# A change to a kernel

A Trainium2 kernel in Tile. Each change is traced through the code before it is run; then its result is given, and at the end why.

## The inputs

From the reference program:

~~~python
D_MODEL = 1024
BATCH = 1
SEQ = 512
DEPTH = 2
DEC_BATCH = 1
DEC_SEQ = 1024
PAST_LEN = 128
N_MIXERS = 2
N_A_LAYERS = (DEPTH + 1) // 2
N_B_LAYERS = DEPTH // 2
A_HEADS = 8
A_Q_LORA = 384
A_KV_LORA = 256
A_NOPE = 128
A_ROPE = 64
A_V = 128
A_WIDTH = A_HEADS * A_V
A_IN = A_Q_LORA + A_KV_LORA + A_ROPE + A_WIDTH
ROPE_THETA = 10000.0
Q_BLOCK = 128
B_WIDTH = 2 * D_MODEL
B_GROUPS = 8
B_GROUP_DIM = B_WIDTH // B_GROUPS
B_CHUNK = 128
B_IN = 3 * B_WIDTH
RMS_EPS = 1e-6
LN_EPS = 1e-5
kernel_name = "hybrid_mla_gmlp_encoder"
_first_inputs = setup_inputs
_narrow_inputs = setup_inputs
~~~

The reference program's inputs, by name, type and shape:

~~~text
x_prompt: float32 [1, 512, 1024]
x_sample: float32 [1, 1024, 1024]
norm_g: float32 [2, 1024]
final_g: float32 [1024]
a_w_in: float32 [1, 1024, 1728]
a_q_norm: float32 [1, 384]
a_kv_norm: float32 [1, 256]
a_w_q_up: float32 [1, 384, 1536]
a_w_kv_up: float32 [1, 256, 2048]
a_w_out: float32 [1, 1024, 1024]
b_w_in: float32 [1, 1024, 6144]
b_ln_g: float32 [1, 2048]
b_ln_b: float32 [1, 2048]
b_w_s: float32 [1, 8, 128, 128]
b_b_s: float32 [1, 8, 128]
b_w_out: float32 [1, 2048, 1024]
~~~

## The kernel

This version passes the check below. Parts that the changes do not touch are left out, as marked.

~~~python
from contextlib import ExitStack
import numpy as np
import concourse.bass as bass
import concourse.tile as tile
from concourse import mybir
from concourse.masks import make_identity
F32 = mybir.dt.float32
F32R = mybir.dt.float32r
AF = mybir.ActivationFunctionType
ALU = mybir.AluOpType
AX = mybir.AxisListType
D = 1024
KD = D // 128
TP, TS = 512, 1024
HEADS = 8
SCALE = float((128 + 64) ** -0.5)
RMS_EPS = 1e-6
LN_EPS = 1e-5
# ... lines 19 to 24 stand in the diff
        self.pos = {k: i for i, k in enumerate(order)}
        self.raw, self.parts = {}, {}
        self.n_dma = self.n_split = 0
# ... lines 28 to 36 stand in the diff
        hi = self.pool.tile([128, 1024], F32R, tag="w_hi", bufs=3, name="w_hi")
        lo = self.pool.tile([128, 1024], F32R, tag="w_lo", bufs=3, name="w_lo")
        self.nc.scalar.copy(hi[:, :n], raw[:, :n])
        self.nc.vector.tensor_tensor(
            out=lo[:, :n], in0=raw[:, :n], in1=hi[:, :n].bitcast(F32), op=ALU.subtract)
        self.parts[self.order[i]] = hi, lo
    def reach(self, keys):
        last = max([self.pos[k] for k in keys], default=-1)
        if last < 0:
            return
        n = len(self.order)
        while self.n_split < min(last + 1 + self.ahead, n) or (
                self.n_dma < min(last + 1 + self.dma_ahead, n)):
            if self.n_dma < n and self.n_dma - self.n_split < 3 and (
                    self.n_dma < last + 1 + self.dma_ahead):
                self._load(self.n_dma)
                self.n_dma += 1
            elif self.n_split < min(last + 1 + self.ahead, n):
# ... lines 55 to 58 left out
    def get(self, key):
        return self.parts[key]
def trunk_kernel(tc, A):
    nc = tc.nc
    pe, act, dve, pool_e = nc.tensor, nc.scalar, nc.vector, nc.gpsimd
    es = ExitStack()
    opened = {}
    def open_pool(name, side="left", **kw):
        es_p = ExitStack()
        p = es_p.enter_context(tc.tile_pool(
            name=name, bufs=1, side=side, reuse_waits="tile", **kw))
        opened[name] = es_p
        return p
    def close_pool(name):
        opened.pop(name).close()
    srcs = {}
    for i in range(14):
        srcs["wa", i] = A["wa"][i]
    for h in range(HEADS):
        srcs["wh", h] = A["wh"][h]
# ... lines 79 to 90 stand in the diff
    prog = []
    def step(fn, *keys):
# ... lines 93 to 99 stand in the diff
        return st["tp"].tile([128, C], dtype, tag="tmp", bufs=5, name=name)
    def mm3(out, terms):
        n = len(terms)
        for i, (lh, ll, rh, rl) in enumerate(terms):
            pe.matmul(out, lh, rh, start=(i == 0), stop=False)
            pe.matmul(out, lh, rl, start=False, stop=False)
            pe.matmul(out, ll, rh, start=False, stop=(i == n - 1))
    def split(hi, lo, src):
        act.copy(hi, src)
        dve.tensor_tensor(out=lo, in0=src, in1=hi.bitcast(F32), op=ALU.subtract)
    def ident4():
        return st["ident"].unsqueeze(1).to_broadcast([128, 4, 128])
    def v4(t):
        return t.rearrange("p (a b) -> p a b", a=4)
    def token_pow(ms, n_feat, eps, n=4):
        dve.tensor_scalar(out=ms[:, :n], in0=ms[:, :n], scalar1=1.0 / n_feat, scalar2=eps,
                          op0=ALU.mult, op1=ALU.add)
        r = st["tp"].tile([128, 4], F32, tag="rstd", bufs=4, name="rstd")
        pool_e.tensor_tensor(out=r[:, :n], in0=ms[:, :n], in1=st["mhalf"][:, :n], op=ALU.pow)
# ... lines 119 to 125 left out
    def ones_mm(parts):
        ps = mm_tile("ps_n")
        pe.matmul(ps, st["onesr"], parts[0], start=True, stop=False)
        pe.matmul(ps, st["onesr"], parts[1], start=False, stop=True)
        return ps
    def norm_r(parts, n_feat, eps=RMS_EPS):
        ps = ones_mm(parts)
        dg = tmp("dg")
# ... lines 134 to 137 left out
    def norm_d(r):
        dg = tmp("dg")
        dve.tensor_tensor(out=v4(dg), in0=ident4(), in1=r.unsqueeze(2).to_broadcast([128, 4, 128]),
                          op=ALU.mult)
        return split_tmp(dg)
    def rstd_of(acc, n_feat, eps=RMS_EPS):
        ps = mm_tile("ps_st")
# ... lines 145 to 149 left out
    def bcast_rstd(r):
        ps = mm_tile("ps_bc")
        for j in range(4):
            pe.matmul(ps[:, ksl(j)], r[:, j:j + 1].to_broadcast([128, 128]),
                      st["ident"], start=True, stop=True)
        return ps
    def sq_acc(acc, src, first, on_dve=False):
        if first:
            s = acc
        elif st["acc_n"] == 4:
            s = st["ap"].tile([128, C], F32, tag="sq", bufs=2, name="sq")
        else:
            s = tmp("sq")
        if on_dve:
            dve.tensor_tensor(out=s, in0=src, in1=src, op=ALU.mult)
        else:
            act.activation(out=s, in_=src, func=AF.Square)
        if not first:
            pool_e.tensor_tensor(out=acc, in0=acc, in1=s, op=ALU.add)
    def vec(i):
        return st["vec"][:, i:i + 1]
    def new_acc():
# ... lines 172 to 178 stand in the diff
        st["ident"] = const.tile([128, 128], F32, name="ident")
        make_identity(nc, st["ident"])
        ones = tmp("ones")
        dve.memset(ones[:, :128], 1.0)
        st["onesr"] = const.tile([128, 128], F32R, name="onesr")
# ... lines 184 to 191 stand in the diff
        act.copy(st["mhalf"], st["mhalf"])
        for g in range(3):
            for k in range(KD):
                st["x1d", g, k] = st["dram"].tile([128, C], F32, name=f"x1_{g}_{k}")
    step(setup)
    def xsrc(b, k, c):
        return A["x" + b][k][:, c * C:(c + 1) * C]
    def ksl(k):
        return slice(k * 128, (k + 1) * 128)
    class AIn:
        def __init__(self, b, n_ch):
            self.b, self.n_ch = b, n_ch
        def open_in(self, side):
            st["ip", self.b] = st["ap"] = open_pool("in" + self.b, side=side)
            st["acc_n"] = 2 * self.n_ch
            for c in range(self.n_ch):
                st["acc", self.b, c] = new_acc()
        def load_split(self, k, c, sq_on_dve=False):
# ... lines 210 to 213 left out
            hi = ip.tile([128, C], F32R, name=f"h_hi{k}_{c}")
            lo = ip.tile([128, C], F32R, name=f"h_lo{k}_{c}")
# ... lines 216 to 229 left out
        def stats2(self, c):
            if self.b == "s":
                bc = bcast_rstd(st.pop(("r0", self.b, c)))
            else:
                bc = ones_mm(st.pop(("n1", self.b, c)))
# ... lines 235 to 237 left out
        def mm(self, f, c):
            wh, wl = st["W"].get(("wa", f))
# ... lines 240 to 242 left out
        def evac(self, f, c):
            b, n_ch = self.b, self.n_ch
            ps = st.pop(("aps", b, f, c))
            rbc = st["rbc", b, c]
            cc = slice(c * C, (c + 1) * C)
            if f < 5:
                if c == 0:
                    st["raw", b, f] = st["gp", b].tile(
                        [128, n_ch * C], F32, tag="g", bufs=8, name="raw")
                raw = st["raw", b, f][:, cc]
                dve.tensor_tensor(out=raw, in0=ps, in1=rbc, op=ALU.mult)
                first = f in (0, 3)
# ... lines 255 to 257 left out
            elif f == 5:
# ... lines 259 to 270 left out
                if c == 0:
                    for nm in ("krh", "krl"):
                        st[nm, b] = st["krp", b].tile([128, n_ch * C], F32R, name=nm)
# ... lines 274 to 289 left out
        def lat2(self, kv, c):
            b = self.b
            bc = (bcast_rstd if b == "s" else ones_mm)(st.pop(("l1", b, kv, c)))
            cc = slice(c * C, (c + 1) * C)
            for f in (3, 4) if kv else (0, 1, 2):
                raw = st["raw", b, f][:, cc]
# ... lines 296 to 300 left out
                hi, lo = st["lat", b, f]
                split(hi[:, cc], lo[:, cc], raw)
    def a_in_s():
        a = AIn("s", 2)
        def begin():
# ... lines 306 to 309 left out
            W = st["W"]
# ... lines 311 to 315 left out
        def mm_part(f, c, ks):
            wh, wl = st["w0"][f]
            ps = st["aps", "s", f, c]
            for k in ks:
                hh, hl = st["h", "s", k, c]
# ... lines 321 to 323 left out
        def k_step(k, c):
            def fn():
                if c == 0:
                    raw = st["W"].pool.tile([128, 384], F32, tag="w_raw", bufs=3, name="w0raw")
                    nc.sync.dma_start(out=raw, in_=A["wa0"][k])
                a.load_split(k, c, sq_on_dve=(c == 0))
                if c == 0:
                    for f in range(3):
                        split(st["w0"][f][0][:, ksl(k)], st["w0"][f][1][:, ksl(k)], raw[:, ksl(f)])
                if c == 1 and k == 0:
                    t = [big_tile(), big_tile()]
                    for f in range(3):
                        st["aps", "s", f, 1] = t[f // 2][:, (f % 2) * C:(f % 2 + 1) * C]
                if c == 0 or k < 4:
                    for f in range(3):
                        mm_part(f, c, [k])
                elif k == 7:
                    for f in range(3):
                        mm_part(f, c, range(4, 8))
# ... lines 343 to 353 left out
        extra = {
# ... lines 355 to 378 left out
        prep = [begin] + [lambda k=k: a.load_split(k, 0) for k in range(KD)]
# ... lines 380 to 384 left out
        extra = {
            0: [lambda: a.stats1(0)],
            2: [lambda: a.stats2(0), begin2] + [lambda f=f: a.evac(f, 0) for f in range(2)],
            5: [lambda: a.lat0(0, 0)],
            6: [lambda: a.lat1(0, 0)],
            7: [lambda: a.lat0(1, 0)],
# ... lines 391 to 393 left out
        steps = []
# ... lines 395 to 402 left out
    def attention(b, n_ch):
        T = n_ch * C
# ... lines 405 to 412 left out
            def fn():
                wh, wl = st["W"].get(("wh", h))
                ps = mm_tile()
                cc = slice(c * C, (c + 1) * C)
                mm3(ps, [(wh[:, ksl(3 + k)], wl[:, ksl(3 + k)],
                          st["lat", b, 3 + k][0][:, cc], st["lat", b, 3 + k][1][:, cc])
                         for k in range(2)])
                if c == 0:
                    st["k", h] = [st["at", b].tile([128, T], F32R, tag="k" + x, bufs=2, name="k" + x)
                                  for x in "hl"]
                split(st["k", h][0][:, cc], st["k", h][1][:, cc], ps)
            return fn, ("wh", h)
        def p_q(h, c):
            def fn():
                wh, wl = st["W"].get(("wh", h))
                ps = mm_tile()
                cc = slice(c * C, (c + 1) * C)
                mm3(ps, [(wh[:, ksl(k)], wl[:, ksl(k)],
                          st["lat", b, k][0][:, cc], st["lat", b, k][1][:, cc])
                         for k in range(3)])
                st["q", h, c] = [st["at", b].tile([128, C], F32R, tag="q" + x, bufs=2, name="q" + x)
                                 for x in "hl"]
                split(st["q", h, c][0], st["q", h, c][1], ps)
# ... lines 436 to 457 left out
                    t = st["at", b].tile([128, C], F32R, tag="qr", bufs=2 + n_ch, name="qr")
# ... lines 459 to 464 left out
        def p_v(p, i):
            def fn():
                wh, wl = st["W"].get(("wp", p))
                ps = mm_tile()
                for e in range(2):
                    tt = ksl(2 * i + e)
                    mm3(ps[:, e * 256:(e + 1) * 256],
                        [(st["lat", b, 3 + k][0][:, tt], st["lat", b, 3 + k][1][:, tt],
                          wh[:, 384 + k * 256:640 + k * 256], wl[:, 384 + k * 256:640 + k * 256])
                         for k in range(2)])
                t = [st["at", b].tile([128, 2, 256], F32R, tag=f"v{x}{i}", bufs=1, name="v" + x)
                     for x in "hl"]
                split(t[0].rearrange("p a b -> p (a b)"), t[1].rearrange("p a b -> p (a b)"), ps)
                st["v", p, i] = t
            return fn, ("wp", p)
        def scores(i):
            h, blk = divmod(i, nb)
# ... lines 482 to 496 left out
        def softmax1(i):
            s = st["s", i]
            sm = st["at", b].tile([128, 4, ns], F32, tag="sm", bufs=4, name="sm")
# ... lines 500 to 503 left out
            pt = st["at", b].tile([128, ns, T], F32, tag="p", bufs=2, name="p")
# ... lines 505 to 508 left out
        def softmax2(i):
            pt, sm = st["p", i]
# ... lines 511 to 523 left out
        def transp_evac(i):
            for j2, ps in enumerate(st.pop(("pst", i))):
                hf, e = (j2, i % 2) if n_ch == 2 else (0, j2)
                if e == 0:
                    st["pt", hf] = [st["at", b].tile([128, 4, 256], F32R, tag=f"pt{x}{hf}", bufs=1,
                                                     name="pt" + x) for x in "hl"]
                hi, lo = (t[:, :, ksl(e)] for t in st["pt", hf])
                split(hi, lo, ps.rearrange("p (a b) -> p a b", a=4))
        def pv(ci):
# ... lines 533 to 544 left out
        first = [(begin,)] + [p_k(0, c) for c in range(n_ch)] + [p_q(0, 0)] + p_qr(0, 0)
# ... lines 546 to 617 left out
    class AOut:
        def __init__(self, b, n_ch, g0):
            self.b, self.n_ch, self.g0 = b, n_ch, g0
        def split_go(self, h, c):
            t = [st["go_pool"].tile([128, C], F32R, name=f"go{x}{h}") for x in "hl"]
            cc = slice(c * C, (c + 1) * C)
            split(t[0], t[1], st["gate", self.b, h][:, cc])
            st["go", self.b, h, c] = t
        def out(self, f, c):
            g = self.g0 + c
            x = tmp("x")
            nc.sync.dma_start(out=x, in_=xsrc(self.b, f, c))
            wh, wl = st["W"].get(("wao", f))
            ps = mm_tile()
            mm3(ps, [(wh[:, ksl(k)], wl[:, ksl(k)], *st["go", self.b, k, c]) for k in range(KD)])
            dve.tensor_tensor(out=x, in0=ps, in1=x, op=ALU.add)
            nc.sync.dma_start(out=st["x1d", g, f], in_=x)
            if f == 0:
                st["acc1", g] = new_acc()
            sq_acc(st["acc1", g], x, f == 0)
        def stats0(self, c):
            g = self.g0 + c
            st["n1", g] = split_tmp(st.pop(("acc1", g)))
# ... lines 641 to 660 stand in the diff
            for j in range(8):
                d = 8 * i + j
                o = ksl(j // 2)
# ... lines 664 to 772 stand in the diff
            st["fr"] = norm_d(norm_r(st.pop("f0"), D))
        def fin2():
            scale_out(ones_mm(st.pop("fr")), slice(0, C))
        def scale_out(bc, o):
            for f in range(KD):
                y = st["y", f // 4][:, f % 4, o]
                dve.scalar_tensor_tensor(out=y, in0=y, scalar=vec(V_FG + f), in1=bc,
                                         op0=ALU.mult, op1=ALU.mult)
                nc.sync.dma_start(out=A["y"][f][:, g * C + o.start:g * C + o.stop], in_=y)
        def half_norm(hf, sq):
            ps = mm_tile("ps_st")
            for j in range(2):
                js = ksl(2 * hf + j)
                pe.matmul(ps[:, j:j + 1], st["acc2", g][:, js], st["one"][:, 0:1],
                          start=True, stop=False)
                pe.matmul(ps[:, j:j + 1], sq[:, ksl(j)], st["one"][:, 0:1], start=False, stop=True)
            ms = ms_tile()
            dve.tensor_copy(ms[:, 0:2], ps[:, 0:2])
            st["hr"] = token_pow(ms, D, RMS_EPS, 2)
        def half_scale(hf):
            r = st.pop("hr")
            ps = mm_tile("ps_bc")
# ... lines 795 to 809 stand in the diff
                pe.matmul(ps, wh[:, ksl(kk)], sh, start=(k == 0), stop=False)
                pe.matmul(ps, wh[:, ksl(kk)], sl, start=False, stop=False)
# ... lines 812 to 820 stand in the diff
                    sq_acc(st["acc2", g], y, f == 0)
# ... lines 822 to 828 stand in the diff
                else:
# ... lines 830 to 846 stand in the diff
        return fin0, fin1, fin2
    def steps(lst):
        for s in lst:
            step(*s)
    a_in_s()
    first_s, main_s = attention("s", 2)
    first_p, main_p = attention("p", 1)
    steps(first_s)
    prep_p, mm_p = a_in_p(first_p)
    weave = [(57 + (0 if i == 0 else min(1 + (i - 1) * 6 // 8, 7)), f) for i, f in enumerate(prep_p)]
    main_s(weave, [mm_p[0], mm_p[2]])
    steps(mm_p[1:2] + mm_p[3:])
    out_s, out_p = AOut("s", 2, 0), AOut("p", 1, 2)
    def open_out0():
        close_pool("inp")
        st["go_pool"] = st["ap"] = open_pool("outs0", side="right")
        st["acc_n"] = 2
# ... lines 864 to 866 left out
    def open_out1():
        close_pool("latp")
        st["op"] = open_pool("outp")
        st["go_pool"] = open_pool("outs1")
    step(open_out1)
    for h in range(KD):
        step(lambda h=h: out_s.split_go(h, 1))
    for f in range(KD):
# ... lines 875 to 878 left out
                step(lambda: out_s.stats0(0)) if c == 0 else step(lambda: out_s.stats(0))
            if f == 2 and c == 0:
                step(lambda: st.update(go_pool=st["op"]))
            if f > 1 and c or f > 5:
                step(lambda i=(f - 2 if c else f): out_p.split_go(i, 0))
    def end_out_s():
# ... lines 885 to 891 stand in the diff
            step(lambda: out_s.stats0(1))
# ... lines 893 to 927 stand in the diff
            pass
    seq, live = [], []
    inst = {}
    prog2 = []
    for keys, fn in prog:
        ks = []
        for k in keys:
            if k not in live:
                live.append(k)
                if len(live) > 4:
                    live.pop(0)
                inst[k] = inst.get(k, -1) + 1
                seq.append((k, inst[k]))
            ks.append((k, inst[k]))
        prog2.append((ks, fn))
    order = seq
    for k, i in seq:
        srcs[k, i] = srcs[k]
    for keys, fn in prog2:
        if "W" in st:
            W = st["W"]
# ... lines 949 to 963 left out
def _layout(I):
    def kp(w):
        return w.reshape(-1, 128, w.shape[-1]).transpose(1, 0, 2)
    def flat(a):
        return a.reshape(a.shape[:-2] + (-1,))
    A = {}
    A["xs"] = I["x_sample"][0].T.reshape(KD, 128, TS)
    A["xp"] = I["x_prompt"][0].T.reshape(KD, 128, TP)
    wi = I["a_w_in"][0]
    kr = wi[:, 640:704]
    wi = np.concatenate([wi[:, :640], kr, kr, wi[:, 704:]], 1)
    A["wa0"] = np.ascontiguousarray(kp(wi[:, :384]).transpose(1, 0, 2))
    A["wa"] = np.stack([flat(kp(wi[:, f * 128:(f + 1) * 128])) for f in range(14)])
    wq = I["a_w_q_up"][0].reshape(384, HEADS, 192)
    wkv = I["a_w_kv_up"][0].reshape(256, HEADS, 256)
    A["wh"] = np.stack([np.concatenate([flat(kp(wq[:, h, :128])), flat(kp(wkv[:, h, :128]))], -1)
                        for h in range(HEADS)])
    A["wp"] = np.stack([np.concatenate(
        [flat(kp(wq[:, 2 * p:2 * p + 2, 128:].reshape(384, 128))),
         flat(kp(wkv[:, 2 * p:2 * p + 2, 128:].reshape(256, 256)))], -1)
        for p in range(HEADS // 2)])
# ... lines 985 to 995 stand in the diff
        for f in range(8)])
    A["wst"] = I["b_w_s"][0].transpose(2, 0, 1)
    A["bs"] = I["b_b_s"][0].reshape(1, 1024)
    A["vec"] = np.concatenate([v.reshape(-1, 128).T for v in (
        I["norm_g"][0], I["norm_g"][1], I["final_g"], I["a_q_norm"][0], I["a_kv_norm"][0],
        I["b_ln_g"][0], I["b_ln_b"][0])], 1)
    A["cos"], A["sin"] = _tables()
    return {k: np.ascontiguousarray(v) for k, v in A.items()}
def kernel(**inputs):
    import concourse.bacc as bacc
    from concourse.bass_utils import run_bass_kernel_spmd
    arrays = _layout({k: np.asarray(v) for k, v in inputs.items()})
    nc = bacc.Bacc("TRN2", target_bir_lowering=False, num_devices=1)
    A = {k: nc.dram_tensor(k, a.shape, mybir.dt.from_np(a.dtype), kind="ExternalInput").ap()
         for k, a in arrays.items()}
    A["y"] = nc.dram_tensor("y", (KD, 128, TS + TP), F32, kind="ExternalOutput").ap()
    with tile.TileContext(nc) as tc:
        trunk_kernel(tc, A)
# ... lines 1014 to 1016 left out
~~~

## The check

Each version is built for the chip and then run in the instruction-level simulator with its race detector on. The run must end, and the outputs must be finite and agree with the reference within bounds. A version can fail by a data race, a semaphore race, a deadlock, NaN or inf, wrong values, a read of memory that it has not written, or a refusal by the build. The simulator fills memory that was never written with NaN and refuses most reads of bytes that still belong to an earlier tile. Tile gives a tile its slot at its first write; tiles of one tag take their slots in the order in which the code first writes them, while other ready work may be reordered; a deadlock over slots is found when the kernel is built. The race detector takes semaphore waits and drains, with what follows from them, as order. Queue order serves between TensorE's matmuls and transposes, except in the row-tile case below; on another engine it does not order a compute instruction's write after an earlier compute instruction's read, whatever the distance. It also counts as data races, when nothing orders them, two engines on one PSUM bank and 32-partition quadrant, reads included; two matmuls from different row tiles of one tiling mode into one bank and quadrant; and two Pool instructions in which different Q7 cores both read or both write the same 16 partitions, the cores being counted from each operand's start partition. A wait on an engine's compute instruction covers its earlier compute instructions. Most reads of SBUF or PSUM bytes last written under another tensor's name are refused, padding included.

## Change 1, to the kernel above

~~~diff
--- before.py
+++ after.py
@@ -19,6 +19,11 @@
 C = 512
 V_NG0, V_NG1, V_FG, V_QG, V_KVG, V_LG, V_LB = 0, 8, 16, 24, 27, 29, 45
 N_VEC = 61
+H = 384
+LEFT = ("A11", "A12", "S2", "S1", "S3", "S4", "A22")
+BANK = "XYXZXZX"
+PV = 28
+N_BW = (2 * PV + 16 * 7) // 2
 class Weights:
     def __init__(self, nc, pool, srcs, order, ahead, dma_ahead):
         self.nc, self.pool, self.srcs, self.order = nc, pool, srcs, order
@@ -28,9 +33,12 @@
         self.ahead, self.dma_ahead = ahead, dma_ahead
     def _load(self, i):
         src = self.srcs[self.order[i]]
-        n = src.shape[-1]
+        parts = src() if callable(src) else [src]
         t = self.pool.tile([128, 1024], F32, tag="w_raw", bufs=3, name="w_raw")
-        self.nc.sync.dma_start(out=t[:, :n], in_=src)
+        n = 0
+        for a in parts:
+            self.nc.sync.dma_start(out=t[:, n:n + a.shape[-1]], in_=a)
+            n += a.shape[-1]
         self.raw[i] = t, n
     def _split(self, i):
         raw, n = self.raw.pop(i)
@@ -79,12 +87,9 @@
         srcs["wao", h] = A["wao"][h]
     for p in range(HEADS // 2):
         srcs["wp", p] = A["wp"][p]
-    for d in range(16):
-        srcs["wbu", d] = A["wbu"][d]
-        srcs["wbg", d] = A["wbg"][d]
-    for c in range(4):
-        for u in range(4):
-            srcs["wbv", c, u] = A["wbv"][c, u]
+    for G in range(2):
+        for n in range(N_BW):
+            srcs["bw", G, n] = lambda n=n: bw_src(n)
     for f in range(8):
         for u in range(2):
             srcs["wbo", f, u] = srcs["wbo2", f, u] = A["wbo"][f, u]
@@ -93,7 +98,7 @@
         prog.append((keys, fn))
     st = {}
     def mm_tile(name="mm"):
-        return st["ps"].tile([128, C], F32, tag="mm", bufs=4, name=name)
+        return st["ps"].tile([128, C], F32, tag=st["mm"], bufs=4, name=name)
     def big_tile(name="big"):
         return st["ps"].tile([128, 2 * C], F32, tag="big", bufs=2, name=name)
     def tmp(name="tmp", dtype=F32):
@@ -172,7 +177,7 @@
         return st["ap"].tile([128, C], F32, tag="acc", bufs=st["acc_n"], name="acc")
     def setup():
         st["W"] = Weights(nc, open_pool("w", side="right"), srcs, order, 1, 3)
-        st["ps"] = open_pool("psum", space=bass.MemoryType.PSUM)
+        st["ps"], st["mm"] = open_pool("psum", space=bass.MemoryType.PSUM), "mm"
         const = open_pool("const")
         st["tp"] = open_pool("tmp")
         st["dram"] = open_pool("dram", space=bass.MemoryType.DRAM)
@@ -184,8 +189,9 @@
         act.copy(st["onesr"], ones[:, :128])
         st["one"] = const.tile([128, 2], F32, name="one")
         dve.memset(st["one"], 1.0)
-        st["mhalf"] = const.tile([128, 4], F32, name="mhalf")
+        st["mhalf"] = const.tile([128, 6], F32, name="mhalf")
         dve.memset(st["mhalf"], -0.5)
+        st["r1"] = const.tile([128, 12], F32, name="r1")
         st["vec"] = const.tile([128, N_VEC], F32, name="vec")
         nc.sync.dma_start(out=st["vec"], in_=A["vec"])
         st["const"] = const
@@ -641,20 +647,32 @@
         def stats(self, c):
             g = self.g0 + c
             r = norm_r(st.pop(("n1", g)), D)
-            keep = st["const"].tile([128, 4], F32, name=f"r1_{g}")
-            pool_e.tensor_copy(keep, r)
-            st["r1", g] = keep
+            pool_e.tensor_copy(st["r1"][:, 4 * g:4 * g + 4], r)
     def b_setup():
         bp = st["b2"] = open_pool("b2", side="right")
         st["wsT"] = bp.tile([128, 8, 128], F32, name="wsT")
         nc.sync.dma_start(out=st["wsT"], in_=A["wst"])
         st["R"] = bp.tile([128, 16, 128], F32, name="R")
-        st["ones"] = bp.tile([128, 128], F32, name="ones")
-        dve.memset(st["ones"], 1.0)
+        st["h2a"] = open_pool("h2a", side="right")
+        st["ws"] = open_pool("ws", side="right")
+        st["hq"] = open_pool("hq", side="right")
+        dp = st["dram"]
+        for vu in range(2):
+            st["Sv", vu] = dp.tile([128, 4, 4, C], F32, name=f"sv{vu}")
+        for i in range(16):
+            st["Su", i] = dp.tile([128, 4, C], F32, name=f"su{i}")
+        for G in range(2):
+            st["v2d", G] = dp.tile([128, 6, 2048], F32, name=f"v2d{G}")
+            for d in range(16):
+                st["sd", G, d] = dp.tile([128, 2 * H], F32, name=f"sd{G}_{d}")
+            for k in range(4):
+                st["gbd", G, k] = dp.tile([128, 3 * H], F32, name=f"gbd{G}_{k}")
     def b_bias(i):
         def fn():
             rs = mm_tile("rs")
-            pe.matmul(rs, st["ones"], st["wsT"][:, i * 4:(i + 1) * 4, :].rearrange("p a b -> p (a b)"),
+            ones = tmp("ones")[:, :128]
+            dve.memset(ones, 1.0)
+            pe.matmul(rs, ones, st["wsT"][:, i * 4:(i + 1) * 4, :].rearrange("p a b -> p (a b)"),
                       start=True, stop=True)
             bs = tmp("bs")
             nc.sync.dma_start(out=bs, in_=A["bs"][:, i * C:(i + 1) * C].to_broadcast([128, C]))
@@ -664,109 +682,263 @@
                 dve.scalar_tensor_tensor(out=st["R"][:, d, :], in0=rs[:, o], scalar=vec(V_LB + d),
                                          in1=bs[:, o], op0=ALU.mult, op1=ALU.add)
         return fn
-    def b_prep(g):
-        def start0():
-            st["n2"] = norm_d(st["r1", g])
-        def start():
-            bc = ones_mm(st.pop("n2"))
-            t = st["b2"].tile([128, C], F32, tag="rbc", bufs=1, name="rbc")
-            act.copy(t, bc)
-            st["rbc1"] = t
+    def w_sums(u):
+        def fn():
+            raw = st["ws"].tile([128, 4, C], F32, tag="ws_raw", bufs=1, name="ws_raw")
+            sm = st["ws"].tile([128, 4, C], F32, tag="ws_sum", bufs=1, name="ws_sum")
+            if u < 8:
+                vu, kt = divmod(u, 4)
+                src, dst = A["wv"][vu][:, :, kt, :], st["Sv", vu][:, :, kt, :]
+            else:
+                src, dst = A["wug"][u - 8], st["Su", u - 8]
+            nc.sync.dma_start(out=raw, in_=src)
+            for o, a, b, op in ((sm[:, 1], raw[:, 2], raw[:, 3], ALU.add),
+                                (sm[:, 0], sm[:, 1], raw[:, 0], ALU.subtract),
+                                (sm[:, 2], raw[:, 0], raw[:, 2], ALU.subtract),
+                                (sm[:, 3], raw[:, 1], sm[:, 0], ALU.subtract)):
+                dve.tensor_tensor(out=o, in0=a, in1=b, op=op)
+            nc.sync.dma_start(out=dst, in_=sm)
+        return fn
+    def bw_piece(q):
+        at = {"A11": (0, 0), "A12": (0, 1), "A22": (0, 3),
+              "S2": (1, 0), "S1": (1, 1), "S3": (1, 2), "S4": (1, 3)}
+        if q < 2 * PV:
+            vu, j = divmod(q, PV)
+            i, kt = divmod(j, 4)
+            s, blk = at[LEFT[i]]
+            t = st["Sv", vu] if s else A["wv"][vu]
+            return (s, vu), t.rearrange("p a b c -> p (a b c)"), blk * 4 + kt
+        n, i = divmod(q - 2 * PV, 7)
+        s, blk = at[LEFT[i]]
+        t = st["Su", n] if s else A["wug"][n]
+        return (s, 2 + n), t.rearrange("p a b -> p (a b)"), blk
+    def bw_src(n):
+        (a, ta, i), (b, tb, j) = bw_piece(2 * n), bw_piece(2 * n + 1)
+        if a == b and j == i + 1:
+            return [ta[:, i * C:(j + 1) * C]]
+        return [ta[:, i * C:(i + 1) * C], tb[:, j * C:(j + 1) * C]]
+    def bw_parts(G, q):
+        hi, lo = st["W"].get(("bw", G, q // 2))
+        o = slice(q % 2 * C, q % 2 * C + C)
+        return hi[:, o], lo[:, o]
+    def b_prep(G):
+        def rb0(h):
+            def fn():
+                dg = tmp("dg")[:, :H]
+                r = st["r1"][:, 6 * G + 3 * h:6 * G + 3 * h + 3]
+                dve.tensor_tensor(out=dg.rearrange("p (a b) -> p a b", a=3),
+                                  in0=st["ident"].unsqueeze(1).to_broadcast([128, 3, 128]),
+                                  in1=r.unsqueeze(2).to_broadcast([128, 3, 128]), op=ALU.mult)
+                t = tmp("sh", F32R), tmp("sl", F32R)
+                split(t[0][:, :H], t[1][:, :H], dg)
+                st["n2", h] = t
+            return fn
+        def rb1(h):
+            def fn():
+                a, b = st.pop(("n2", h))
+                ps = mm_tile("ps_n")
+                pe.matmul(ps[:, :H], st["onesr"], a[:, :H], start=True, stop=False)
+                pe.matmul(ps[:, :H], st["onesr"], b[:, :H], start=False, stop=True)
+                if h == 0:
+                    st["rbc1"] = st["hq"].tile([128, 2 * H], F32, tag="rbc", bufs=1, name="rbc")
+                act.copy(st["rbc1"][:, h * H:(h + 1) * H], ps[:, :H])
+            return fn
         def one(k):
             def fn():
-                x = tmp("x1")
-                nc.sync.dma_start(out=x, in_=st["x1d", g, k])
-                dve.scalar_tensor_tensor(out=x, in0=x, scalar=vec(V_NG1 + k), in1=st["rbc1"],
-                                         op0=ALU.mult, op1=ALU.mult)
-                hl = [st["b2"].tile([128, C], F32R, tag=f"h2{e}{k}", bufs=1, name="h2" + e)
+                Q = st["hq"].tile([128, 7, H], F32, tag="hQ", bufs=1, name="hQ")
+                for j in range(2):
+                    x = st["hq"].tile([128, 2 * H], F32, tag="hx", bufs=1, name="hx")
+                    t0 = 2 * H * G
+                    while t0 < 2 * H * (G + 1):
+                        g, o = divmod(t0, C)
+                        n = min(C - o, 2 * H * (G + 1) - t0)
+                        nc.sync.dma_start(out=x[:, t0 - 2 * H * G:t0 - 2 * H * G + n],
+                                          in_=st["x1d", g, k + 4 * j][:, o:o + n])
+                        t0 += n
+                    dve.scalar_tensor_tensor(
+                        out=Q[:, j:j + 5:4, :], in0=x.rearrange("p (a b) -> p a b", a=2),
+                        scalar=vec(V_NG1 + k + 4 * j),
+                        in1=st["rbc1"].rearrange("p (a b) -> p a b", a=2),
+                        op0=ALU.mult, op1=ALU.mult)
+                for o, a, b in ((3, 4, 0), (2, 5, 3), (4, 5, 4), (6, 1, 2)):
+                    dve.tensor_tensor(out=Q[:, o, :], in0=Q[:, a, :], in1=Q[:, b, :], op=ALU.subtract)
+                nc.sync.dma_start(out=st["gbd", G, k], in_=Q[:, 4:7, :].rearrange("p a b -> p (a b)"))
+                hl = [st["h2a"].tile([128, 4 * H], F32R, tag=f"ga{e}{k}", bufs=1, name="ga" + e)
+                      for e in "hl"]
+                split(hl[0], hl[1], Q[:, 0:4, :].rearrange("p a b -> p (a b)"))
+                st["ga", k] = hl
+            return fn
+        return [rb0(0), rb0(1), rb1(0), rb1(1)] + [one(k) for k in range(4)]
+    def b_prep2(G):
+        def one(k):
+            def fn():
+                x = st["h2b"].tile([128, 3 * H], F32, tag="gbx", bufs=1, name="gbx")
+                nc.sync.dma_start(out=x, in_=st["gbd", G, k])
+                hl = [st["h2b"].tile([128, 3 * H], F32R, tag=f"gb{e}{k}", bufs=1, name="gb" + e)
                       for e in "hl"]
                 split(hl[0], hl[1], x)
-                st["h2", k] = hl
+                st["gb", k] = hl
             return fn
-        return [start0, start] + [one(k) for k in range(KD)]
-    def b_v(g):
-        def evac(fc, tt, ps):
-            if fc == 0:
-                st["v2", tt] = st["vp"].tile([128, 2048], F32, tag="v2", bufs=4, name="v2")
-                st["bn", tt] = st["vp"].tile([128, 4, 6], F32, tag="bn", bufs=4, name="bn")
-            v = st["v2", tt][:, fc * C:(fc + 1) * C]
-            act.activation(out=v, in_=ps, func=AF.Gelu)
-            dve.bn_stats(out=st["bn", tt][:, fc, :], in_=v)
+        return [one(k) for k in range(4)]
+    def right(i, k, o=slice(0, H)):
+        t, j = (st["ga", k], i) if i < 4 else (st["gb", k], i - 4)
+        return [a[:, j * H + o.start:j * H + o.stop] for a in t]
+    def bank(role):
+        return st["ps"].tile([128, C], F32, tag="x" if role == "X" else "y", bufs=4, name=role)
+    def chain3(ps, lhs, rhs, first, last):
+        (lh, ll), (rh, rl) = lhs, rhs
+        pe.matmul(ps, lh, rh, start=first, stop=False, skip_group_check=True)
+        pe.matmul(ps, lh, rl, start=False, stop=False, skip_group_check=True)
+        pe.matmul(ps, ll, rh, start=False, stop=last, skip_group_check=True)
+    def gather(i, ps, keep, new, n, sink):
+        X, Y, Z = (ps.get(r) for r in "XYZ")
+        def held(src):
+            t = new("t")[:, :n]
+            act.copy(t, src[:, :n])
+            return t
+        if i == 0:
+            keep["t1"] = held(X)
+        elif i == 1:
+            sink(0, 0, keep.pop("t1"), Y[:, :n])
+        elif i == 2:
+            keep["t2"] = held(X)
+        elif i == 3:
+            keep["t5"] = held(Z)
+        elif i == 4:
+            sink(1, 1, keep.pop("t5"), X[:, :n])
+        elif i == 5:
+            sink(0, 1, keep.pop("t2"), Z[:, :n])
+        else:
+            sink(1, 0, None, X[:, :n])
+    def b_v(G):
         out = []
-        for fc in range(4):
-            for u in range(4):
-                def fn(fc=fc, u=u):
-                    wh, wl = st["W"].get(("wbv", fc, u))
-                    if u == 0:
-                        if fc % 2:
-                            st["vps"] = [mm_tile() for _ in range(4)]
-                        else:
-                            b2 = [big_tile() for _ in range(2)]
-                            st["vps"] = [b2[i // 2][:, (i % 2) * C:(i % 2 + 1) * C] for i in range(4)]
-                    for tt in range(4):
-                        for kk in range(2):
-                            k = 2 * u + kk
-                            w = slice(kk * C, (kk + 1) * C)
-                            hh, hl = st["h2", k]
-                            ps = st["vps"][tt]
-                            pe.matmul(ps, hh[:, ksl(tt)], wh[:, w], start=(k == 0), stop=False)
-                            pe.matmul(ps, hh[:, ksl(tt)], wl[:, w], start=False, stop=False)
-                            pe.matmul(ps, hl[:, ksl(tt)], wh[:, w], start=False, stop=(k == 7))
-                    if u == 3:
-                        for tt in range(4):
-                            evac(fc, tt, st["vps"][tt])
-                out.append((fn, ("wbv", fc, u)))
+        for vu in range(2):
+            banks = [{} for _ in range(3)]
+            keeps = [{} for _ in range(3)]
+            def sink_of(j, vu=vu):
+                def sink(fi, th, held, ps):
+                    tt, fc = 3 * th + j, 2 * vu + fi
+                    if ("bn", tt) not in st:
+                        st["bn", tt] = st["pv"].tile([128, 4, 6], F32, tag=f"bn{tt}", bufs=1, name="bn")
+                    c = st["pv"].tile([128, C], F32, tag="c", bufs=5, name="c")
+                    if held is not None:
+                        dve.tensor_tensor(out=c, in0=ps, in1=held, op=ALU.add)
+                        ps = c
+                    act.activation(out=c, in_=ps, func=AF.Gelu)
+                    dve.bn_stats(out=st["bn", tt][:, fc, :], in_=c)
+                    nc.sync.dma_start(out=st["v2d", G][:, tt, fc * C:(fc + 1) * C], in_=c)
+                return sink
+            def new(_):
+                return st["pv"].tile([128, C], F32, tag="t", bufs=4, name="t")
+            for i in range(7):
+                for k in range(4):
+                    q = vu * PV + 4 * i + k
+                    def fn(i=i, k=k, q=q, banks=banks, keeps=keeps, sink_of=sink_of, new=new):
+                        w = bw_parts(G, q)
+                        for j in range(3):
+                            if k == 0 and i in (0, 1, 3):
+                                banks[j][BANK[i]] = bank(BANK[i])
+                            chain3(banks[j][BANK[i]], right(i, k, ksl(j)), w,
+                                   k == 0 and i in (0, 1, 3), k == 3)
+                        if k == 3:
+                            for j in range(3):
+                                gather(i, banks[j], keeps[j], new, C, sink_of(j))
+                    out.append((fn, ("bw", G, q // 2)))
         def norm():
-            mv = st["vp"].tile([128, 4, 4], F32, tag="mv", bufs=1, name="mv")
-            for tt in range(4):
-                dve.bn_aggr(out=mv[:, tt, 0:2], in_=st["bn", tt].rearrange("p a b -> p (a b)"))
+            mv = st["mv"] = st["b2"].tile([128, 6, 4], F32, tag="mv", bufs=1, name="mv")
+            for tt in range(6):
+                dve.bn_aggr(out=mv[:, tt, 0:2], in_=st.pop(("bn", tt)).rearrange("p a b -> p (a b)"))
             dve.tensor_scalar(out=mv[:, :, 2], in0=mv[:, :, 1], scalar1=LN_EPS, scalar2=None, op0=ALU.add)
             pool_e.tensor_tensor(out=mv[:, :, 3], in0=mv[:, :, 2], in1=st["mhalf"], op=ALU.pow)
-            for tt in range(4):
-                v = st["v2", tt]
-                dve.tensor_scalar(out=v, in0=v, scalar1=mv[:, tt, 0:1], scalar2=mv[:, tt, 3:4],
-                                  op0=ALU.subtract, op1=ALU.mult)
         out.append((norm,))
         return out
-    def b_ug(g):
-        for pair in range(8):
-            ds = (2 * pair, 2 * pair + 1)
-            for nm, func in (("wbu", AF.Gelu), ("wbg", AF.Silu)):
-                for d in ds:
-                    def fn(d=d, nm=nm):
-                        wh, wl = st["W"].get((nm, d))
-                        ps = mm_tile()
-                        mm3(ps, [(wh[:, ksl(k)], wl[:, ksl(k)], *st["h2", k]) for k in range(KD)])
-                        st["ug", nm, d] = ps
-                    step(fn, (nm, d))
-                def ev(ds=ds, nm=nm, func=func):
-                    for d in ds:
-                        t = st["b3"].tile([128, C], F32, tag="ug", bufs=4, name="ug")
-                        act.activation(out=t, in_=st.pop(("ug", nm, d)), func=func)
-                        st["uge", nm, d] = t
-                step(ev)
-            def sp(ds=ds):
-                for d in ds:
-                    ps = big_tile("sv")
-                    for tt in range(4):
-                        pe.matmul(ps[:, ksl(tt)], st["v2", tt][:, ksl(d)], st["wsT"][:, d // 2, :],
+    def b_ug(G):
+        def load_v(p):
+            def fn():
+                v = st["pu"].tile([128, 6, 256], F32, tag="vin", bufs=2, name="vin")
+                nc.sync.dma_start(out=v, in_=st["v2d", G][:, :, p * 256:(p + 1) * 256])
+                for tt in range(6):
+                    dve.tensor_scalar(out=v[:, tt, :], in0=v[:, tt, :], scalar1=st["mv"][:, tt, 0:1],
+                                      scalar2=st["mv"][:, tt, 3:4], op0=ALU.subtract, op1=ALU.mult)
+                st["vin", p] = v
+            return fn
+        def new(_):
+            return st["pu"].tile([128, H], F32, tag="t", bufs=4, name="t")
+        def unit(n, func, outs):
+            banks, keep = {}, {}
+            def sink(fi, th, held, ps):
+                o = outs[fi]
+                part = o[:, th * H:(th + 1) * H]
+                if held is not None:
+                    dve.tensor_tensor(out=part, in0=ps, in1=held, op=ALU.add)
+                    if (fi, th) == (0, 1):
+                        act.activation(out=o, in_=o, func=func)
+                    elif fi:
+                        act.activation(out=part, in_=part, func=func)
+                else:
+                    act.activation(out=part, in_=ps, func=func)
+            for i in range(7):
+                q = 2 * PV + 7 * n + i
+                def fn(i=i, q=q):
+                    wh, wl = bw_parts(G, q)
+                    if i == 0:
+                        for _ in range(2):
+                            outs.append(st["pu"].tile([128, 2 * H], F32, tag="uo", bufs=6, name="uo"))
+                    if i in (0, 1, 3):
+                        banks[BANK[i]] = bank(BANK[i])
+                    for k in range(4):
+                        chain3(banks[BANK[i]][:, :H], (wh[:, ksl(k)], wl[:, ksl(k)]), right(i, k),
+                               k == 0 and i in (0, 1, 3), k == 3)
+                    gather(i, banks, keep, new, H, sink)
+                step(fn, ("bw", G, q // 2))
+        def mix(p, u, e):
+            def fn():
+                d = 2 * p + e
+                sv = st["pu"].tile([128, 2 * H], F32, tag="sv", bufs=2, name="sv")
+                for h in range(2):
+                    ps = bank("sv")
+                    for j in range(3):
+                        pe.matmul(ps[:, ksl(j)], st["vin", p][:, 3 * h + j, ksl(e)], st["wsT"][:, p, :],
                                   start=True, stop=True)
-                    sv = tmp("sv")
                     dve.scalar_tensor_tensor(
-                        out=sv.rearrange("p (a b) -> p a b", a=4),
-                        in0=ps[:, :C].rearrange("p (a b) -> p a b", a=4),
+                        out=sv[:, h * H:(h + 1) * H].rearrange("p (a b) -> p a b", a=3),
+                        in0=ps[:, :H].rearrange("p (a b) -> p a b", a=3),
                         scalar=vec(V_LG + d),
-                        in1=st["R"][:, d:d + 1, :].to_broadcast([128, 4, 128]),
+                        in1=st["R"][:, d:d + 1, :].to_broadcast([128, 3, 128]),
                         op0=ALU.mult, op1=ALU.add)
-                    dve.tensor_tensor(out=sv, in0=sv, in1=st.pop(("uge", "wbu", d)), op=ALU.mult)
-                    dve.tensor_tensor(out=sv, in0=sv, in1=st.pop(("uge", "wbg", d)), op=ALU.mult)
-                    hl = [st["b3"].tile([128, C], F32R, tag=f"s{e}{d}", bufs=1, name="s" + e)
-                          for e in "hl"]
-                    split(hl[0], hl[1], sv)
-                    st["sf", d] = hl
-            step(sp)
+                dve.tensor_tensor(out=u[e], in0=sv, in1=u[e], op=ALU.mult)
+            return fn
+        def end(p, u, g):
+            def fn():
+                for e in range(2):
+                    dve.tensor_tensor(out=u[e], in0=u[e], in1=g[e], op=ALU.mult)
+                    nc.sync.dma_start(out=st["sd", G, 2 * p + e], in_=u[e])
+            return fn
+        step(load_v(0))
+        for p in range(8):
+            u, g = [], []
+            unit(2 * p, AF.Gelu, u)
+            if p < 7:
+                step(load_v(p + 1))
+            for e in range(2):
+                step(mix(p, u, e))
+            unit(2 * p + 1, AF.Silu, g)
+            step(end(p, u, g))
+    def s_load(g, d):
+        def fn():
+            x = tmp("s")
+            t0 = g * C
+            while t0 < (g + 1) * C:
+                G, o = divmod(t0, 2 * H)
+                n = min(2 * H - o, (g + 1) * C - t0)
+                nc.sync.dma_start(out=x[:, t0 - g * C:t0 - g * C + n], in_=st["sd", G, d][:, o:o + n])
+                t0 += n
+            hl = [st["po"].tile([128, C], F32R, tag=f"s{e}{d}", bufs=1, name="s" + e) for e in "hl"]
+            split(hl[0], hl[1], x)
+            st["sf", d] = hl
+        return fn
     def b_out(g, extra, last):
-        H = C // 2
+        HC = C // 2
         def fin0():
             st["f0"] = split_tmp(st.pop(("acc2", g)))
         def fin1():
@@ -795,15 +967,15 @@
             for j in range(2):
                 pe.matmul(ps[:, ksl(j)], r[:, j:j + 1].to_broadcast([128, 128]),
                           st["ident"], start=True, stop=True)
-            scale_out(ps[:, :H], slice(hf * H, hf * H + H))
+            scale_out(ps[:, :HC], slice(hf * HC, hf * HC + HC))
         def out(f, u, key, o):
             n = o.stop - o.start
             wh, wl = st["W"].get(key)
             if u == 0:
-                st["ops"] = mm_tile()
-                st["xr"] = tmp("xr")
-                nc.sync.dma_start(out=st["xr"][:, :n], in_=st["x1d", g, f][:, o])
-            ps = st["ops"][:, :n]
+                st["ops", f] = mm_tile()
+                st["xr", f] = tmp("xr")
+                nc.sync.dma_start(out=st["xr", f][:, :n], in_=st["x1d", g, f][:, o])
+            ps = st["ops", f][:, :n]
             for kk in range(KD):
                 k = 8 * u + kk
                 sh, sl = (t[:, o] for t in st["sf", k])
@@ -812,9 +984,9 @@
                 pe.matmul(ps, wl[:, ksl(kk)], sh, start=False, stop=(k == 15))
             if u == 1:
                 if ("y", f // 4) not in st or f % 4 == 0 and o.start == 0:
-                    st["y", f // 4] = st["vp"].tile([128, 4, C], F32, tag="v2", bufs=4, name="y")
+                    st["y", f // 4] = st["po"].tile([128, 4, C], F32, tag="y", bufs=2, name="y")
                 y = st["y", f // 4][:, f % 4, o]
-                dve.tensor_tensor(out=y, in0=ps, in1=st["xr"][:, :n], op=ALU.add)
+                dve.tensor_tensor(out=y, in0=ps, in1=st["xr", f][:, :n], op=ALU.add)
                 if f == 0:
                     st["acc2", g] = new_acc()
                 if n == C:
@@ -822,7 +994,7 @@
                     return
                 sq = tmp("sq")[:, :n]
                 act.activation(out=sq, in_=y, func=AF.Square)
-                hf = o.start // H
+                hf = o.start // HC
                 if (f, hf) in ((6, 0), (7, 1)):
                     a = st["acc2", g][:, o]
                     pool_e.tensor_tensor(out=a, in0=a, in1=sq, op=ALU.add)
@@ -830,17 +1002,18 @@
                     st["hsq"] = sq
         todo = [(f, "wbo", slice(0, C)) for f in range(KD)]
         if last:
-            lo, hi = slice(0, H), slice(H, C)
+            lo, hi = slice(0, HC), slice(HC, C)
             todo[6:] = [(6, "wbo", lo), (7, "wbo", lo), (7, "wbo", hi), (6, "wbo2", hi)]
-        for i, (f, nm, o) in enumerate(todo):
-            for u in range(2):
+        todo = [(i, *t, u) for i, t in enumerate(todo) for u in range(2)]
+        todo[1], todo[2] = todo[2], todo[1]
+        for i, f, nm, o, u in todo:
                 key = (nm, f, u)
                 step(lambda a=(f, u, key, o): out(*a), key)
                 if i == 8:
                     step((lambda: half_norm(0, st["hsq"])) if u == 0 else lambda: half_scale(0))
-            for e in extra[:1 if i < 2 else 2]:
-                step(e)
-            extra = extra[1 if i < 2 else 2:]
+                for e in extra[:1]:
+                    step(e)
+                extra = extra[1:]
         if last:
             step(lambda: half_norm(1, st["hsq"]))
             step(lambda: half_scale(1))
@@ -885,7 +1058,7 @@
         close_pool("outs1")
         st["ap"] = st["op"]
     step(end_out_s)
-    prep = [b_setup] + b_prep(0) + [b_bias(0), b_bias(1)]
+    prep = [b_setup] + b_prep(0) + [w_sums(i) for i in range(4)] + [b_bias(0), b_bias(1)]
     for f in range(KD):
         step(lambda f=f: out_p.out(f, 0), ("wao", f))
         if f == 0:
@@ -893,35 +1066,65 @@
         if f == 1:
             step(lambda: out_s.stats(1))
             step(lambda: (close_pool("outs0"), close_pool("gates")))
-        for _ in range(2 if f else 0):
+        for _ in range(3 if f else 0):
             if prep:
                 step(prep.pop(0))
-    def open_v():
-        st["vp"] = open_pool("v", side="right")
-    step(open_v)
-    v0 = b_v(0)
     for f in prep:
         step(f)
-    steps(v0[:2])
     step(lambda: out_p.stats0(0))
-    steps(v0[2:3])
     step(lambda: out_p.stats(0))
-    steps(v0[3:])
-    def open_b3():
+    def open_b():
+        close_pool("hq")
         close_pool("outp")
         close_pool("gatep")
-        st["b3"] = st["ap"] = open_pool("b3")
-        st["acc_n"] = 2
-    step(open_b3)
-    for g in range(3):
-        if g:
-            v = b_v(g)
-            for i in range(3):
-                steps(v[i:i + 1])
-                step(fin[i])
-            steps(v[3:])
-        b_ug(g)
-        fin = b_out(g, b_prep(g + 1) if g < 2 else [], g == 2)
+        close_pool("psum")
+        st["ps"], st["mm"] = open_pool("psumb", space=bass.MemoryType.PSUM), "y"
+    def open_in():
+        st["h2b"] = open_pool("h2b", side="right")
+        st["pv"] = open_pool("pv")
+    def open_ug():
+        close_pool("pv")
+        st["pu"] = open_pool("pu")
+    def open_out(G):
+        close_pool("pu")
+        close_pool("h2b")
+        if G == 0:
+            close_pool("ws")
+        st["po"] = st["ap"] = open_pool("po")
+        st["acc_n"] = 1 + G
+        if G == 0:
+            st["hq"] = open_pool("hq2", side="right")
+    def close_out():
+        close_pool("hq2")
+        close_pool("po")
+    step(open_b)
+    todo_w = list(range(4, 24))
+    for G in range(2):
+        step(open_in)
+        v, prep2 = b_v(G), b_prep2(G)
+        for i, s in enumerate(v):
+            step(*s)
+            if i % 4 == 3 and prep2:
+                step(prep2.pop(0))
+            if G == 0 and i % 4 == 1 and todo_w:
+                step(w_sums(todo_w.pop(0)))
+        step(open_ug)
+        ug0 = len(prog)
+        b_ug(G)
+        if G == 0:
+            at = ug0 + 6
+            for u in todo_w:
+                prog.insert(at, ((), w_sums(u)))
+                at += 12
+        step(lambda G=G: open_out(G))
+        for g in ((0,), (1, 2))[G]:
+            for d in range(16):
+                step(s_load(g, d))
+            fin = b_out(g, b_prep(1) if g == 0 else (list(fin) if g == 2 else []), g == 2)
+            if g == 0:
+                for f in fin:
+                    step(f)
+                step(close_out)
     order = []
     for keys, _ in prog:
         for k in keys:
@@ -985,11 +1188,12 @@
     wo = I["a_w_out"][0]
     A["wao"] = np.stack([flat(kp(wo[:, f * 128:(f + 1) * 128])) for f in range(8)])
     wb = I["b_w_in"][0]
-    A["wbu"] = np.stack([flat(kp(wb[:, d * 128:(d + 1) * 128])) for d in range(16)])
-    A["wbg"] = np.stack([flat(kp(wb[:, 4096 + d * 128:4096 + (d + 1) * 128])) for d in range(16)])
-    A["wbv"] = np.stack([np.stack([
-        flat(kp(wb[u * 256:(u + 1) * 256, 2048 + c * C:2048 + (c + 1) * C])) for u in range(4)])
-        for c in range(4)])
+    def blocks(w):
+        n = w.shape[-1] // 2
+        return w.reshape(2, 4, 128, 2, n).transpose(2, 3, 0, 1, 4).reshape(128, 4, 4, n)
+    A["wv"] = np.stack([blocks(wb[:, 2048 + c * 1024:2048 + (c + 1) * 1024]) for c in range(2)])
+    A["wug"] = np.stack([flat(blocks(wb[:, c + p * 256:c + (p + 1) * 256]))
+                         for p in range(8) for c in (0, 4096)])
     wo = I["b_w_out"][0]
     A["wbo"] = np.stack([np.stack([
         flat(kp(wo[u * 1024:(u + 1) * 1024, f * 128:(f + 1) * 128])) for u in range(2)])
~~~

### Trace

1. Diff hunks in order.
- Constants: H=384, LEFT, BANK, PV=28, N_BW=84.
- `_load`: callable sources, several DMAs into one `w_raw` tile.
- Sources: `bw` keys replace `wbu/wbg/wbv`.
- `mm_tile`: tag from `st["mm"]`. Setup: `mhalf` [128,6], `r1` [128,12].
- `stats`: writes `r1` slices. `b_setup`: pools h2a, ws, hq, and DRAM tiles. `b_bias`: `ones` from tmp.
- `w_sums`, `bw_*`, `b_prep`, `b_prep2`, `gather`, `b_v`, `b_ug`, `s_load`: Winograd products over 768-token groups, PSUM tags x and y, four banks each.
- `b_out`: HC=256, `st["ops", f]`, `st["xr", f]`, y tiles in `po` tag "y" bufs=2, step order changed, extras one per step.
- Driver: pool opens and closes, G and g loops, `list(fin)` as extras for g=2. `_layout`: `wv`, `wug`.

2. Is the algebra right? `blocks` gives index 2*feature half + K half, so 0..3 = A11, A12, A21, A22. `w_sums`: sm1=A21+A22=S1, sm0=S1-A11=S2, sm2=A11-A21=S3, sm3=A12-S2=S4, which matches `at`. In Q, j=0 fills slots 0 and 4 (B11, B12) and j=1 fills 1 and 5 (B21, B22). Then Q3=B12-B11, Q2=B22-Q3, Q4=B22-B12, Q6=B21-Q2. Bank X holds P1, then +P6, +P7, +A22·Q6. Y is P2. Z is P5, then +P3. The sinks give C11=P1+Y, C22=P5+X, C12=(P1+P6)+Z, C21=X. All four are Winograd's outputs.

3. Are PSUM bits kept? Only i=0, 1, 3 with k=0 pass `first=True`, each on a freshly taken bank. X is copied by `held` and then extended without start. The Trainium skill's PSUM page says engine accesses leave the bits alone and permits a synchronised read inside a group. X uses three of four x banks. Y0..Y2 take y banks 0..2, Z0 takes the fourth, and Z1 waits for Y0, which is read at i=1. `psumb` has 4+4=8 banks, opened after `psum` closes. No cycle.

4. Can a weight load run before its sums? Loads go at most four keys beyond the current one. The first S2 key for vu=0 is n=4, loaded at n=0, after w_sums(0..3) in prep. For vu=1 it is n=18, loaded at n=14 (q=28), while w_sums(4..7) come after v steps 1, 5, 9, 13. Steps 1, 5, ..., 53 pop fourteen, units 4..17, giving Su 0..9. Su 10..15 are inserted at ug0+6, +18, ..., +66. Su 10 is used at p=5, about ug0+91 before inserts. Every sum is written before its load.

5. Pairing: unit 0 pairs (A11,A12), (S2,S1), (S3,S4), then A22 with the next A11. An odd unit has (A12,S2), (S1,S3), (S4,A22). Non-adjacent pairs take two DMAs of 512 columns, total 1024, so `w_raw` fits.

6. Tokens: G=0 reads r1 columns 0..5, from g=0 and half of g=1; `stats(1)` precedes b_prep(0) at f=1. G=1 reads columns 6..11. `one` loads 512+256 for G=0 and 256+512 for G=1. `s_load` for g=1 takes 256 from G=0 and 256 from G=1. `Q[:,4:7]` matches `i - 4`. Covered.

7. Space, near the limit in ug: w 36864, b2 12384, h2a 49152, ws 16384, h2b 9*4608=41472, pu 12288+6144+18432+6144=43008, sum 199264. Const is about 1408, tmp 10240, small tiles about 256: about 211168 against about 212,800. Out phase G=0: w+b2+h2a 98400, po 65536+16384+2048=83968, hq2 16896, the rest 11904: 211168. Both fit.

8. Pool order: right side w, b2, h2a, ws, then hq closed first; later h2b is closed before ws, and hq2 sits above h2a. outs0 closes at f=1 before `b_setup` runs. Left side: outp, gatep, then pv, pu, po in turn. The final closing lines are left out, so nothing is concluded on them.

9. tmp slots (five) in b_out(0): xr0, dg, sh0, sl0, xr1, dg, sh1, sl1. At sh1 the live ones are xr0, sh0, sl0, xr1, dg. xr0 is freed by the add of (f0,u1), and sh0/sl0 by rb1(0); neither needs sh1. Other ready work may move ahead, so no cycle is forced. In g=2, fin0 holds two beside xr0 and xr1. fin1's matmuls free those two, and norm_d then needs dg, sh, sl: exactly five.

10. Does `fin` of g=1 still find its own y tiles when run inside g=2? `scale_out` looks up at execution: `y = st["y", f // 4][:, f % 4, o]`. The key has no g. Earlier, all three fins ran during the next group's v steps, before the next `out`.

11. Order now for g=2. The list begins (f0,u0), (f0,u1), (f1,u0); `todo[1], todo[2] = todo[2], todo[1]` gives (f0,u0), (f1,u0), (f0,u1). After each `out` one extra is stepped: `for e in extra[:1]: step(e)`. Trip 0: out(f0,u0), fin0. Trip 1: out(f1,u0), fin1. Trip 2: out(f0,u1), then fin2.

12. In trip 2, u==1, f%4==0 and o.start==0, so `st["y", 0]` becomes a new tile before fin2 is traced. Only `y[:, 0, :]` is written there, by the add of ps and xr. fin2 (closure g=1) then runs `scalar_tensor_tensor(out=y, in0=y, ...)` for f=0..7. For f=0 it takes g=2's row and stores it as g=1's. For f=1 it reads `y[:, 1, :]` of the new tile, whose first write is at (f1,u1), one trip later.

13. Which bytes are those? Tag "y" in `po` has two slots, and g=1 filled both. The new tile reuses g=1's y0 slot, whose last traced users were g=1's own adds and squares. Row 1 therefore still carries bytes written under the earlier tile's name. The read is refused on any schedule, because the binding is fixed when the steps run in list order. No other printed line keeps the old tile object for fin2.

14. Other places: g=0's fins are stepped immediately after its own b_out, so they are correct. half_norm/half_scale in g=2 run at i==8 for half 0 and after the loop for half 1, and use g=2's y tiles, properly.

15. Weighing: the algebra, load order, PSUM and space close. Wrong values for group 1's rows would also result, but the read of unwritten rows 1..3 of the new y tile is certain and refused first. The forecast is a refused read at fin2 of g=1, inside b_out(2).

Verdict before the run: it reads memory that it has not written, or goes out of bounds (chance of passing: 4 in 100).

### Result

The version read memory that it had not written, or went out of bounds.

~~~text
RuntimeError: Attempt to read data for sbuf tensor y_16697 (id: 2322) accessed memory that's potentially conflicting with
  - y_16044 (line 987, 
~~~

## Trying a fix

Steps 10 to 13 found this fault. `y_16697` fits group 2's new `st["y", 0]`, and `y_16044`, made at line 987, fits group 1's tile in that slot; the rest of the message is cut. Group 1's `fin2` must be stepped before `out(f0,u1)` rebinds the key.

~~~diff
--- before.py
+++ after.py
@@ -1012,7 +1012,8 @@
                 if i == 8:
                     step((lambda: half_norm(0, st["hsq"])) if u == 0 else lambda: half_scale(0))
-                for e in extra[:1]:
+                n_e = 2 if last and i == 1 else 1
+                for e in extra[:n_e]:
                     step(e)
-                extra = extra[1:]
+                extra = extra[n_e:]
         if last:
             step(lambda: half_norm(1, st["hsq"]))
~~~

With `last`, trip 1 now steps `fin1` and `fin2` before `out(f0,u1)`, so `fin2` finds group 1's two y tiles and their slots free after it. PSUM tag y then holds two `ops` banks and at most two for the norm, of four; `fin2` takes no tmp tile. Group 0 keeps its order. The remaining risk is a later fault or a race that the refused read hid, since the run stopped before the last group ended. Chance of passing: 80 in 100.

The patched version passed the check.

The pass confirms that the rebinding before `fin2` was the fault, in the simulator only, since the patched version was not run on a chip. The patch cures it and keeps the moved extras, with (f0,u1) no longer between `fin1` and `fin2`. "must be stepped before" is too strong: keys that carry `g`, with a third y slot in the out phase of G=1, would be another place to mend. A third slot of 8192 bytes in both phases would not fit, since G=0's out phase already takes about 211168 of about 212,800. `st["y", f // 4]` still depends on step order.

## Why change 1 failed

The deciding rule is in the check: most reads of SBUF or PSUM bytes last written under another tensor's name are refused, this one included.

Before the change, each group's three closures ran among the next group's first v steps, ahead of its first `out`. The key without `g` therefore still named the tiles of the group being finished.

The code settles harm on a chip too: g=1's first feature row would be stored from g=2's data, and g=2's row would be scaled in place an extra time. Rows 1 to 3 would likely still hold g=1's data.

The trace in hindsight. The verdict was right. Steps 11 to 13 decided it. Step 14 is false in "use g=2's y tiles, properly": row 0 of g=2's tile has already been multiplied in place by g=1's `fin2`, so the half scaling starts from a corrupted row. The space sums recount to 199264, and to about 211168 in both phases. The `w_sums`, pairing and token counts also hold. Step 8 left the final closes open and step 9's `norm_r` rests on left-out lines; the patched version's pass settles both for the simulator, and it showed no second fault.

To carry over. When a group's finishing closures are moved in among the next group's steps, check every dictionary key they look up at call time for one that the next group rebinds first, and whether the tag has slots for both groups' tiles.
